# A change to a kernel

A Trainium2 kernel in Tile. Each change is traced through the code before it is run; then its result is given, and at the end why.

## The inputs

From the reference program:

~~~python
D_MODEL = 1024
BATCH = 1
SEQ = 1024
DEPTH = 1
N_MEM = 256
D_MIX = D_MODEL
ML_HEADS = 4
ML_DH = D_MIX // 2 // ML_HEADS
ML_W = ML_HEADS * ML_DH
ML_CHUNK = 64
CONV_W = 4
FX_HEADS = 8
FX_DH = (D_MIX - ML_W) // FX_HEADS
FX_W = FX_HEADS * FX_DH
Q_BLOCK = 128
X_HEADS = 4
X_DH = D_MODEL // X_HEADS
D_FF = 4 * D_MODEL
EPS = 1e-6
IN_SIZES = (2 * ML_W, ML_W, ML_W, ML_HEADS, ML_HEADS, FX_W, FX_W, FX_W, FX_HEADS)
IN_COLS = 4 * ML_W + 2 * ML_HEADS + 3 * FX_W + FX_HEADS
kernel_name = "hymba_mlstm_fox_hybrid"
_drawn_inputs = setup_inputs
def setup_inputs(seed: int = 0) -> dict:
    key = jax.random.key(seed)
    ks = jax.random.split(key, 24)
    f32 = jnp.float32
    def w(k, shape, fan_in):
        return jax.random.normal(k, shape, f32) * (fan_in ** -0.5)
    def gain(k, shape):
        return 1.0 + 0.1 * jax.random.normal(k, shape, f32)
    def small(k, shape):
        return 0.01 * jax.random.normal(k, shape, f32)
    return {
        "x": jax.random.normal(ks[0], (BATCH, SEQ, D_MODEL), f32),
        "mem": jax.random.normal(ks[1], (BATCH, N_MEM, D_MODEL), f32),
        "ln1": gain(ks[2], (DEPTH, D_MODEL)),
        "w_in": w(ks[3], (DEPTH, D_MODEL, IN_COLS), D_MODEL),
        "ml_conv_w": w(ks[4], (DEPTH, CONV_W, 2 * ML_W), CONV_W),
        "ml_conv_b": small(ks[5], (DEPTH, 2 * ML_W)),
        "ml_b_i": small(ks[6], (DEPTH, ML_HEADS)),
        "ml_b_f": 3.0 + 0.1 * jax.random.normal(ks[7], (DEPTH, ML_HEADS), f32),
        "ml_norm": gain(ks[8], (DEPTH, ML_W)),
        "fx_b_f": 3.0 + 0.1 * jax.random.normal(ks[9], (DEPTH, FX_HEADS), f32),
        "w_out": w(ks[10], (DEPTH, D_MIX, D_MODEL), D_MIX),
        "ln_x": gain(ks[11], (DEPTH, D_MODEL)),
        "ln_mem": gain(ks[12], (DEPTH, D_MODEL)),
        "w_xq": w(ks[13], (DEPTH, D_MODEL, D_MODEL), D_MODEL),
        "w_xkv": w(ks[14], (DEPTH, D_MODEL, 2 * D_MODEL), D_MODEL),
        "w_xo": w(ks[15], (DEPTH, D_MODEL, D_MODEL), D_MODEL),
        "ln2": gain(ks[16], (DEPTH, D_MODEL)),
        "w_ff1": w(ks[17], (DEPTH, D_MODEL, D_FF), D_MODEL),
        "w_ff2": w(ks[18], (DEPTH, D_FF, D_MODEL), D_FF),
        "ln_f": gain(ks[19], (D_MODEL,)),
    }
def setup_inputs(seed=0):
    import zlib
    import numpy as np
    out = dict(_drawn_inputs(seed))
    spreads = {}
    factors = {'ml_conv_b': 8.0,
     'ml_b_i': 64.0,
     'ml_b_f': 30.192,
     'fx_b_f': 31.696,
     'ln_x': 5.23,
     'ln_mem': 3.704}
    for name, (base, spread) in spreads.items():
        noise = np.random.default_rng([zlib.crc32(name.encode()), seed]).standard_normal(out[name].shape)
        drawn = base * np.exp(spread * noise) if base else spread * noise
        out[name] = __import__('jax').numpy.asarray(drawn.astype(out[name].dtype))
    for name, factor in factors.items():
        out[name] = (out[name] * factor).astype(out[name].dtype)
    return out
~~~

## The kernel

This version passes the check below. Parts that the changes do not touch are left out, as marked.

~~~python
from contextlib import ExitStack, contextmanager
import numpy as np
import concourse.bass as bass
import concourse.tile as tile
from concourse import mybir
from concourse._compat import with_exitstack
F32 = mybir.dt.float32
F32R = mybir.dt.float32r
AF = mybir.ActivationFunctionType
ALU = mybir.AluOpType
PSUM = bass.MemoryType.PSUM
DRAM = bass.MemoryType.DRAM
COMPUTE = (mybir.EngineType.PE, mybir.EngineType.Activation, mybir.EngineType.DVE, mybir.EngineType.Pool)
P = 128
T = 1024
TH = 512
D = 1024
KT = D // P
NM = 256
MLH = 4
FXH = 8
FXD = 64
# ... lines 23 to 35 left out
def hybrid_layer(ctx: ExitStack, tc: tile.TileContext, a: dict, out: bass.AP):
    nc = tc.nc
    v, s, g = nc.vector, nc.scalar, nc.gpsimd
    pool = ctx.enter_context(tc.tile_pool(name="sb", bufs=1))
    psum = ctx.enter_context(tc.tile_pool(name="ps", bufs=1, space=PSUM))
    dram = ctx.enter_context(tc.tile_pool(name="dr", bufs=1, space=DRAM))
# ... lines 42 to 45 left out
    def sb(tag, shape, bufs, dt=F32):
        return pool.tile(shape, dt, tag=tag, name=name(tag), bufs=bufs)
    def act(dt=F32R):
        return sb("act", [P, 8, TH], 7, dt)
    def quarters(dt=F32):
        t = act(dt).rearrange("p (i a) b -> p i (a b)", i=4)
        return [t[:, i] for i in range(4)]
    BUFS = dict(a=1, b=2, c=2, d=2, e=2, f=2, p=2, y=1)
    def w4(shape=(P, 1024), dt=F32):
        t = sb("w4", [P, 1024], 5, dt)[: shape[0]]
        return t.rearrange("p (a b) -> p a b", b=shape[2]) if len(shape) == 3 else t
    def z4():
        return sb("z4", [P, T + 3], 2)
    def w2(tag, n=512, dt=F32, p=P):
        return sb("r_" + tag, [P, 512], BUFS[tag], dt)[:p, :n]
# ... lines 61 to 63 left out
    def ps_tile(tag):
        return psum.tile([P, 512], F32, tag=tag, name=name(tag), bufs=PBUFS[tag])
    def sc():
        return ps_tile("sc")
    def tp():
        return ps_tile("tp")
    def ov_():
        return ps_tile("ov")
    turn = [0]
    banks = ["mm", "tp", "m2", "tp"]
    def mm():
        tag = banks[turn[0] % len(banks)]
        turn[0] += 1
        return ps_tile(tag)
    def const(n, shape, dt=F32):
        return pool.tile(shape, dt, tag=n, name=n, bufs=1)
    load = nc.sync.dma_start
# ... lines 81 to 91 left out
    vec = const("vec", [P, a["vec"].shape[1]])
    busy = ov_()
    for _ in range(15):
        nc.tensor.matmul(busy[:, :P], ident, ident, start=True, stop=True)
    def split(hi, lo, src, scale=None):
        if scale is None:
            s.activation(hi, src, AF.Copy)
            return v.tensor_tensor(out=lo, in0=src, in1=hi.bitcast(F32), op=ALU.subtract)
# ... lines 100 to 105 stand in the diff
    def in_order(engines=COMPUTE):
        traced = nc.cur_bb.bb.instructions
        last = traced[-1]
        yield
        start = next(k for k in reversed(range(len(traced))) if traced[k] is last) + 1
        for i in traced[start:]:
            if i.engine not in engines:
                continue
# ... lines 114 to 121 left out
    def rotate(*tags):
        spare[tags] = spare.get(tags, -1) + 1
        return w2(tags[spare[tags] % len(tags)])
    def weights(src, n=1024):
        return weight_parts(weight_load(src, n))
    def weight_load(src, n=1024):
        raw = sb("wr", [P, 1024], 2)[:, :n]
        load(raw, src)
        return raw
    def weight_parts(raw):
        n = raw.shape[1]
        hi = sb("wh", [P, 1024], 3, F32R)[:, :n]
        lo = sb("wl", [P, 1024], 3, F32R)[:, :n]
        split(hi, lo, raw)
        return hi, lo
    def mm3(ps, w, x, first, last, more=False):
        nc.tensor.matmul(ps, w[1], x[0], start=first, stop=False, skip_group_check=more)
        nc.tensor.matmul(ps, w[0], x[1], start=False, stop=False, skip_group_check=more)
        nc.tensor.matmul(ps, w[0], x[0], start=False, stop=last, skip_group_check=more)
    def both(pair, f):
        return f(pair[0]), f(pair[1])
    def rsqrt_cols(out_, sums, scale, n, over=None):
# ... lines 144 to 162 left out
    def square_sum(acc, x, first, by=s, add=v):
# ... lines 164 to 170 left out
    def rsqrt_sums(acc, r, nt, parts=1, bank=None, over=None):
        ps = (bank or ov_)()
        for t in range(nt):
            for e in range(parts):
                at = (e * nt + t) * P
                nc.tensor.matmul(ps[:, t : t + 1], acc[:, at : at + P], ones, start=e == 0, stop=e == parts - 1)
        rsqrt_cols(r, ps[:, :nt], 1.0 / D, nt, over)
    def rsqrt_row(acc, r, nt, parts=1, bank=None, over=None):
# ... lines 179 to 183 left out
    def to_row(dst, cols, n, at, bank=None):
        ps = (bank or ov_)()
# ... lines 186 to 190 left out
    row = const("row", [P, T])
    rcol = const("rcol", [P, 8])
    def proj(w, x, tiles, kn=KT, order=None, into=None):
        wv = both(w, lambda t: t.rearrange("p (k c) -> p k c", k=kn))
        for half, n in order or [(hf, n) for n in range(tiles) for hf in range(2)]:
            ps = mm() if into is None else into
            for k in range(kn):
                mm3(ps, both(wv, lambda t: t[:, k, n * P : (n + 1) * P]), both(x[half], lambda t: t[:, k]), k == 0, k == kn - 1)
            yield n, half, ps
    VEC = {}
    at = 0
    for n_, w_ in (("ln1", 8), ("ln_x", 8), ("ln_mem", 8), ("ln2", 8), ("ln_f", 8), ("conv_w", 32), ("conv_b", 8), ("ml_norm", 4), ("b_i", 1), ("b_f", 1)):
        VEC[n_] = at
# ... lines 204 to 209 left out
    def mem_prepare():
        acc = w2("b")
        for i in range(KT // 2):
            raw = w2("ffde"[i])
# ... lines 214 to 216 left out
            hi = w2("p", dt=F32R)
            for e in range(2):
                c = slice(e * NM, e * NM + NM)
                gain = vec[:, VEC["ln_mem"] + 2 * i + e :][:, 0:1]
                split(hi[:, c], raw[:, c].bitcast(F32R), raw[:, c], gain)
            for x in nc.cur_bb.bb.instructions[traced:]:
                if i > 1 and x.engine == mybir.EngineType.Activation:
                    tc.add_manual_dep(
                        x,
                        last_evicted.name,
                        mybir.DependencyInfo(mybir.DependencyClass.NoSync, mybir.DependencyReason.DATA),
                        reason="behind the first values",
                    )
            for p_, t in enumerate((hi.bitcast(F32), raw)):
                load(hmd[:, p_, 2 * i : 2 * i + 2], t.rearrange("p (k c) -> p k c", k=2))
        rsqrt_sums(acc, rcol_m, 2, 2)
    xa = act(F32)
# ... lines 234 to 245 stand in the diff
    def load_x(hf, k):
        load(xs[hf][k], a["x"][:, k, hf * TH : hf * TH + TH])
    raws = [sb("wr", [P, 1024], 2) for _ in range(2)]
    wg_raw = z4()[:, : KT * 16].rearrange("p (k c) -> p k c", k=KT)
    for k in range(KT):
        if k == 1:
            load(wg_raw, a["w_gate"])
        if k % 2 == 0:
            c = slice(k % 4 * 256, k % 4 * 256 + 512)
            load(raws[k // 4][:, c], a["w_mv"][0, k // 4, :, c])
        load_x(0, k)
    for k in range(KT):
        load_x(1, k)
    GC = 16
    WV = 256 + GC
    ws = [(sb("wh", [P, 1024], 3, F32R), sb("wl", [P, 1024], 3, F32R)) for _ in range(2)] + [(w4(dt=F32R), z4()[:, :1024].bitcast(F32R))]
    ws = [both(w, lambda z: z[:, : n * WV].rearrange("p (k c) -> p k c", k=n)) for w, n in zip(ws, (3, 3, 2))]
    tiles = [[ps_tile(t)[:, :WV] for t in ts] for ts in (("mm", "tp", "m2", "tp"), ("sc", "sc", "sc"))]
# ... lines 264 to 282 left out
    GW = 12
    z, e, q, lf = (small[:, i:j].rearrange("p (t c) -> p t c", c=c) for i, j, c in ((0, 128, GC), (128, 224, GW), (224, 320, GW), (320, 416, GW)))
    def first_sink(hf, t):
        ps = tiles[hf][t]
# ... lines 287 to 324 left out
    tiles[1].append(ps_tile("mm")[:, :WV])
# ... lines 326 to 331 left out
    def row_first():
        to_row(row, rcol, 8, rowd[0:1])
    ps = ov_()
    for to, n_, b in ((0, 4, "b_i"), (4, GW, "b_f")):
# ... lines 336 to 339 left out
    s.activation(e, e, AF.Exp, scale=-1.0)
# ... lines 341 to 346 left out
    steps, cum, rel, run = (t[:GW] for t in quarters())
    on = w4((GW, T))
# ... lines 349 to 354 left out
    def gate_rows():
        ips = []
        for hf in range(2):
            ps = mm()
            for j in range(4):
                nc.tensor.transpose(ps[:GW, j * P : (j + 1) * P], lf[:, 4 * hf + j], ident)
            s.activation(steps[:, hf * TH : hf * TH + TH], ps[:GW], AF.Copy)
        for hf in range(2):
            ips.append(mm())
            for j in range(4):
                nc.tensor.transpose(ips[hf][:MLH, j * P : (j + 1) * P], z[:, 4 * hf + j, 0:MLH], ident)
        v.tensor_tensor_scan(out=cum, data0=on, data1=steps, initial=0.0, op0=ALU.mult, op1=ALU.add)
        for hf in range(2):
            c = slice(hf * TH, hf * TH + TH)
            v.tensor_tensor(out=rel[0:MLH, c], in0=ips[hf][:MLH], in1=cum[0:MLH, c], op=ALU.subtract)
        v.tensor_tensor_scan(out=run[0:MLH], data0=rel[0:MLH], data1=rel[0:MLH], initial=0.0, op0=ALU.max, op1=ALU.max)
        top = steps
        v.tensor_tensor(out=top[0:MLH], in0=cum[0:MLH], in1=run[0:MLH], op=ALU.add)
        neg = on
        v.tensor_scalar(out=neg[0:MLH], in0=run[0:MLH], scalar1=-1.0, scalar2=None, op0=ALU.mult)
        load(rows, neg[0:MLH])
        load(rels, rel[0:MLH, :TH])
    def gate_cols():
        for dst, src in ((gcol, rel), (emc, steps)):
            tps = ov_()
            for j in range(8):
                nc.tensor.transpose(tps[:, j * MLH : (j + 1) * MLH], src[0:MLH, j * P : (j + 1) * P], ident[:MLH, :MLH])
            s.activation(dst.rearrange("p a b -> p (a b)"), tps[:, : 8 * MLH], AF.Copy if dst is gcol else AF.Exp, scale=1.0 if dst is gcol else -1.0)
        cut = (w4(dt=F32R)[:GW], w4(dt=F32R)[:GW])
        for sign in range(2):
# ... lines 385 to 418 stand in the diff
        load(cols[:, 0:1], rows[hd : hd + 1, TH - 1 : TH].broadcast_to([P, 1]))
# ... lines 420 to 430 stand in the diff
        split(kh, kl, kt)
# ... lines 432 to 444 stand in the diff
    def carry(hd, q, y, m1, c, n_):
        e = w2("c")
        load(e, rows[hd : hd + 1, TH:].broadcast_to([P, TH]))
        s.activation(e, e, AF.Exp, bias=m1)
        ps = mm()
# ... lines 450 to 460 stand in the diff
        sqs = col("sqs", 8)
        for hf in range(2):
            nmb = w2("a")
            load(nmb, rows[hd : hd + 1, hf * TH : hf * TH + TH].broadcast_to([P, TH]))
            num = ov_()
            acc = den1 if hf else w2("b")
            last = 4 * hf + 3
            for j in range(4 * hf, last + 1):
                d0 = j - 4 * hf
                c0 = min(d0 * P, 256)
                sp = sc()
                ks = both(k, lambda z: z[:, j * P : (j + 1) * P])
                mm3(sp[:, c0:], ks, both(q, lambda z: z[:, hf * TH + c0 : hf * TH + TH]), True, True)
                wt = acc if j == 0 else w2("c")
                s.activation(wt[:, c0:], nmb[:, c0:], AF.Exp, bias=gcol[:, j, hd : hd + 1])
                n_ = d0 * P + P - c0
                g.affine_select(out=wt[:, c0 : c0 + n_], in_=wt[:, c0 : c0 + n_], pattern=[[1, n_]], compare_op=ALU.is_ge, fill=0.0, base=c0 - d0 * P, channel_multiplier=-1)
                v.scalar_tensor_tensor(out=wt[:, c0:], in0=sp[:, c0:], scalar=float(P) ** -0.5, in1=wt[:, c0:], op0=ALU.mult, op1=ALU.mult)
                wh, wl = w2("d", dt=F32R), w2("e", dt=F32R)
# ... lines 480 to 486 stand in the diff
                nsb = num1
                v.tensor_tensor(out=nsb, in0=num, in1=nsb, op=ALU.add)
                s.activation(sq, nsb, AF.Square)
            else:
                nsb = w2("f")
                s.activation(nsb, num, AF.Copy)
                s.activation(sq, num, AF.Square)
            ps = sc()
# ... lines 495 to 498 left out
            nums.append(nsb)
# ... lines 500 to 506 left out
        yield
        for hf in range(2):
            fb = w2("a")
            at = facd[hd : hd + 1]
            if hf == 0:
                to_row(fb, fac, 8, at, sc)
            else:
                load(fb, at[:, TH:].broadcast_to([P, TH]))
            yield
            y = nums[hf]
            v.scalar_tensor_tensor(out=y, in0=y, scalar=vec[:, VEC["ml_norm"] + hd : VEC["ml_norm"] + hd + 1], in1=fb, op0=ALU.mult, op1=ALU.mult)
            v.scalar_tensor_tensor(out=y, in0=og[:, hf * TH : hf * TH + TH], scalar=1.0, in1=y, op0=ALU.add, op1=ALU.mult)
            yh, yl = w2("y", dt=F32R), y.bitcast(F32R)
            split(yh, yl, y, 0.5)
# ... lines 521 to 573 stand in the diff
    for _ in range(2):
        t = act().rearrange("p a b -> p (a b)").rearrange("p (i c) -> p i c", i=4)
        for at_, i in ((0, 3), (96, 2)):
            g.memset(t[at_ : at_ + 32, 2:4].bitcast(F32), 0.0)
            g.memset(t[at_ : at_ + 2, i].bitcast(F32), 1.0)
        stacks.append(t)
    coming = []
    def fx_load(hd):
        n, e = divmod(hd, 2)
        hs = stacks[hd % 2]
        rng = slice(e * FXD, e * FXD + FXD)
        even, odd, mid = slice(0, P, 2), slice(1, P, 2), slice(32, 32 + FXD)
        for rows_, i, which, part in ((even, 0, 0, 0), (odd, 0, 0, 1), (even, 1, 1, 0), (odd, 1, 1, 0), (mid, 2, 0, 0), (mid, 3, 1, 1)):
            coming.append((hs[rows_, i], fqk[which, part, n, rng, :]))
        for at_, i, sign in ((0, 2, 0), (96, 3, 1)):
            coming.append((hs[at_ : at_ + 2, i], decay[sign, :, MLH + hd, :]))
    def fx_step():
        if coming:
            dst, src = coming.pop(0)
            load(dst.bitcast(F32), src)
    class Tile:
        def __init__(self, hd, i, pt):
            self.hd, self.i, self.pt = hd, i, pt
            self.wid = (i + 1) * P
            self.parts = [(c0, min(c0 + TH, self.wid)) for c0 in range(0, self.wid, TH)]
            self.mxs, self.dens = col("mx", 2), col("den", 2)
            self.ps = []
        def score(self, e):
            qs, kh, qs2, kl = (stacks[self.hd % 2][:, i] for i in range(4))
# ... lines 603 to 609 left out
        def top(self, e):
# ... lines 611 to 613 left out
            else:
                v.tensor_tensor_reduce(
# ... lines 616 to 618 left out
                    scale=-1.0,
# ... lines 620 to 622 left out
                    accum_out=self.mxs[:, e : e + 1],
# ... lines 624 to 628 left out
        def scale(self):
            den = self.dens[:, 0:1]
            if len(self.parts) > 1:
                v.scalar_tensor_tensor(out=den, in0=den, scalar=self.mxs[:, 0:1], in1=self.dens[:, 1:2], op0=ALU.mult, op1=ALU.add)
            v.reciprocal(den, den)
            for e, c in enumerate(self.parts):
                x = self.pt[:, slice(*c)]
                g.tensor_scalar(out=x, in0=x, scalar1=den, scalar2=self.mxs[:, 0:1] if e + 1 < len(self.parts) else 1.0, op0=ALU.mult, op1=ALU.mult)
    cut_turn = [0]
    class Values:
        def __init__(self, hd, hf, j, pts, fv, ov):
            self.hd, self.hf, self.j, self.pts, self.fv, self.ov = hd, hf, j, pts, fv, ov
            self.d0 = max(0, j - 4 * hf)
            self.last = j == 4 * hf + 3
        def turn(self):
# ... lines 644 to 659 left out
        def add(self):
            c0 = min(self.d0 * P, 256)
            for t in self.p[::-1]:
                nc.tensor.matmul(self.ov[:, c0:], self.fv[:, self.j], t[:, c0:], start=self.j == 0 and t is self.p[1], stop=self.last and t is self.p[0])
# ... lines 664 to 677 left out
        hi, lo = w2("y", dt=F32R), om[hf].bitcast(F32R)
# ... lines 679 to 685 left out
        for hd in range(FXH):
# ... lines 687 to 703 left out
    def value_steps():
        fvs = {0: fv_load(0)}
        for hd in range(FXH):
            if hd == FXH - 1:
                mix_fx_in()
            for hf in range(2):
                ov = ov_()
# ... lines 711 to 721 left out
    def key_unit(n):
        def run(ws):
            w = both(ws[0], lambda t: t.rearrange("p (k c) -> p k c", k=KT))
            ps = mm()
            for k in range(KT):
                mm3(ps[:, :NM], both(w, lambda t: t[:, k]), (hm[:, 0, k], hm[:, 1, k]), k == 0, k == KT - 1)
                yield 1.8, k == KT - 1, lambda: sink(ps)
        def sink(ps):
            t = rotate(*ROOM).rearrange("p (e c) -> p e c", e=2)
            v.tensor_tensor(out=t[:, 1], in0=ps[:, :NM], in1=row_m, op=ALU.mult)
            def store():
                split(t[:, 0].bitcast(F32R), t[:, 1].bitcast(F32R), t[:, 1])
                return lambda: void(load(kxd[n // 2, :, :, n % 2], t))
            return store
        return [a["w_xk"][n]], run
    def value_unit(hd):
        def run(ws):
            ws = [both(w, lambda t: t.rearrange("p (k c) -> p k c", k=4)) for w in ws]
            for t in range(2):
                ps = mm()[:, :NM]
                for k in range(KT):
                    x = (hm[:, 0, k, t * P : (t + 1) * P], hm[:, 1, k, t * P : (t + 1) * P])
                    mm3(ps, x, both(ws[k // 4], lambda z: z[:, k % 4]), k == 0, k == KT - 1)
                    yield 1.8, k == KT - 1, lambda: sink(t, ps)
        def sink(t, ps):
            o = rotate(*ROOM).bitcast(F32R).rearrange("p (e c) -> p e c", e=2)
            split(o[:, 0], o[:, 1], ps, rcol_m[:, t : t + 1])
            return lambda: void(load(vxd[hd, :, :, t], o.bitcast(F32)))
# ... lines 750 to 754 left out
        for _ in range(KX):
# ... lines 756 to 763 left out
    def mix_step():
        if pieces:
            dst, src = pieces.pop(0)
# ... lines 767 to 770 left out
    def out_unit(hf, n):
        def run(ws):
            while n == 0 and pieces:
                mix_step()
            if n == 4 and hf == 0:
                mix_in(1)
            if hf == 0 or n + 1 < KT:
                x_in(hf + (n + 1) // KT, (n + 1) % KT)
            x = xs.pop((hf, n))
            w = both(ws[0], lambda t: t.rearrange("p (k c) -> p k c", k=MLH + KX))
            ps = mm()
            for k in range(MLH + KX):
                mm3(ps, both(w, lambda t: t[:, k]), mixes[hf][k], k == 0, k == MLH + KX - 1)
                yield 2.6, k == MLH + KX - 1, lambda: sink(x, ps)
        def sink(x, ps):
# ... lines 786 to 793 stand in the diff
    raws_, ages, cuts_, halves, last_raw = [], [], {}, [0], []
    now = [0, 0, False]
    def raw_load():
        n = len(raws_)
        if n < len(sources):
            src = sources[n][1]
            raw = sb("wr", [P, 1024], 2)[:, : src.shape[-1]]
            last_raw[:] = [load(raw, src)]
            raws_.append(raw)
            ages.append(now[1])
    def cut_half():
        n, e = divmod(halves[0], 2)
        raw = raws_[n]
        c = raw.shape[-1]
        if e == 0:
            cuts_.setdefault(sources[n][0], []).append(tuple(sb(t, [P, 1024], 3, F32R)[:, :c] for t in ("wh", "wl")))
        hi, lo = cuts_[sources[n][0]][-1]
# ... lines 811 to 826 left out
        for u, (srcs, run) in enumerate(units):
# ... lines 828 to 836 left out
    parts, steps_, fill = score_parts(), value_steps(), filler()
# ... lines 838 to 841 left out
    def slot(values, until):
        with in_order((*COMPUTE, mybir.EngineType.SP) if values or until else COMPUTE):
# ... lines 844 to 846 left out
            closing = bool(ended)
# ... lines 848 to 886 left out
            while spent[0] < until:
                step = next(fill, None)
                if step is None:
                    break
                spent[0] += step[0]
                if step[1]:
                    late.append(step[2])
                    break
            if until and cut_next() and spent[0] + 6 < until:
                cut_next()
        return x
    fx_load(0)
    fx_load(1)
    while coming:
        fx_step()
    for i in range(LEAD_):
# ... lines 903 to 915 stand in the diff
        if n == 2:
            cut_for(0)
    while adds or late or ended or stores:
        n += 1
        slot(False, (n - DELAY) * RATE)
    now[2] = True
    for step in fill:
        cut_next()
        late.extend([step[2]] if step[1] else [])
        late.extend(filter(None, [late.pop(0)()] if late else []))
    while late:
        late.extend(filter(None, [late.pop(0)()]))
    banks[:] = ["mm", "tp", "m2", "tp"]
    h2 = act(), act()
    x1_accs = [w2("b"), w2("b")]
# ... lines 931 to 933 left out
    def full_sink(n, hf, ps):
# ... lines 935 to 938 left out
        done = load(x1d[hf, :, n], t)
# ... lines 940 to 948 left out
    for n0 in (0, 4):
        ws = [weights(a["w_out_b"][n0 // 2 + i], 6 * P) for i in range(2)]
        for hf in range(2):
# ... lines 952 to 1004 left out
    for at, (hd, i) in enumerate(x_jobs):
# ... lines 1006 to 1012 left out
        r2, r1 = x_raws[hd]
        x11, x12, x21, x22 = r1[:, :TH], r1[:, TH:], r2[:, :TH], r2[:, TH:]
# ... lines 1015 to 1018 left out
        hi, lo = (sb(t, [P, 1024], 3, F32R) for t in ("wh", "wl"))
# ... lines 1020 to 1029 left out
    def query_blocks(hd):
        q = [q_room(kk) for kk in range(2)]
        u, t = w2("f"), w2("f")
        u12, u22, p1 = u[:, :256], u[:, 256:], t[:, :256]
        held = {}
        def give(kk, e, x):
            split(*both(q[kk], lambda t: t[:, e * 256 : e * 256 + 256]), x, 1.0 / 16.0)
        def add(out_, ps, x):
            v.tensor_tensor(out=out_, in0=ps, in1=x, op=ALU.add)
        for n, i in enumerate(X_ORDER):
            while x_prep and x_first[x_prep[0]] <= 7 * hd + n + X_LEAD:
                left_query(*x_prep.pop(0))
            at_ = {1: "mm", 2: "mm", 5: "m2", 3: "m2", 6: "sc", 7: "sc", 4: "sc"}[i]
# ... lines 1043 to 1066 left out
    def cross_head(hd, hf, q, oh, ol):
# ... lines 1068 to 1075 left out
        den, rden, mxc = col("den", 4), col("rden", 4), col("mx", 4)
# ... lines 1077 to 1095 left out
        for kk in range(2):
            n = 2 * hd + kk
            ov = ov_()
# ... lines 1099 to 1101 left out
    x2d = dram.tile([P, KT // 2, 2, 2, TH], F32, name="x2d")
    ys, free = [[], []], []
    def y_next(hf):
        if not free:
            n = len(ys[0]) + len(ys[1])
            if n < 10:
                x = w4()
                free.extend((x[:, :TH], x[:, TH:]))
            else:
                free.append(w2("def"[(n - 10) % 3]))
        ys[hf].append(free.pop(0))
    NB = 8
    ORDER = ("11", "t1", "t3", "t2", "21", "t4", "22")
    right = [dram.tile([7, P, 2, 2, TH], F32, name=f"right{b}") for b in range(NB - 1)]
    plain = dram.tile([4, P, 2, 2, TH], F32, name="plain")
    cycle = ("sc", "mm", "tp", "sc", "m2", "tp", "sc", "ov")
# ... lines 1118 to 1125 stand in the diff
    H = {}
    def raw_pair(p_, n0, n1):
        raws = [sb("wr", [P, 1024], 2) if p_ % 2 else z4()[:, :1024] for _ in range(2)]
        if p_ > 1:
            n0, n1 = n1, n0
        for raw, n in zip(raws, (n0, n1)):
            load(raw, a["w_ff1"][n])
        return raws[::-1] if p_ > 1 else raws
    todo = [(b, k, 4 * b + k, 4 * b + 2 + k) for b in range(NB) for k in range(2)]
    cuts = {}
    def left_up(p_, group):
        if group == 0:
            raws[p_] = raw_pair(p_, *todo[p_][2:])
        r1, r2 = raws[p_]
        x11, x12, x21, x22 = r1[:, :TH], r1[:, TH:], r2[:, :TH], r2[:, TH:]
        hi, lo = (sb(t, [P, 1024], 3, F32R) for t in ("wh", "wl"))
        split(hi, lo, (r1, r2, r1)[group])
        if group == 0:
            h22, l22 = (w2(t, dt=F32R) for t in ("bc" if p_ else "ay"))
            split(h22, l22, x22)
            cuts[p_, 4] = both((h22, l22), lambda t: t.rearrange("p (k c) -> p k c", k=4))
            by = g if p_ > 1 else v
# ... lines 1148 to 1161 left out
    for p_ in range(2, NP - 2):
# ... lines 1163 to 1166 left out
    for at, (p_, i) in enumerate(jobs):
# ... lines 1168 to 1174 left out
    def cut_h(c, hf, ks=range(4)):
        k0 = 4 if c in ("21", "22", "t4") else 0
# ... lines 1177 to 1190 left out
        ps = bank()
# ... lines 1192 to 1194 left out
        for _ in range(2):
            v.tensor_tensor(out=inv[:, c], in0=inv[:, c], in1=rcol[:, c], op=ALU.mult)
    def first_half(n):
        for _, _, ps in proj(weights(a["w_xo"][n]), os_, 1, order=[(0, 0)]):
# ... lines 1199 to 1207 left out
    whole = act(), act()
    os_.append([Rows(enumerate(t[:, n] for n in range(KT))) for t in whole])
    for hd in range(XH):
# ... lines 1211 to 1218 left out
        for _ in cross_head(hd, 0, q, *os_[0]):
# ... lines 1220 to 1224 left out
    for hd in range(XH):
# ... lines 1226 to 1240 left out
        for _ in steps:
# ... lines 1242 to 1244 left out
    H.update({c: h_tile() for c in ("t1", "t2")})
# ... lines 1246 to 1251 left out
        for _, _, ps in proj(w, os_, 1, order=[(1, 0)]):
# ... lines 1253 to 1257 left out
    parts = [[ys[hf][4 * i + k] for k in range(4)] for i in range(2) for hf in range(2)]
# ... lines 1259 to 1271 left out
        def __init__(self, p_):
            self.p_ = p_
            self.u = {}
        def add(self, out_, ps, x):
            v.tensor_tensor(out=out_, in0=ps, in1=x, op=ALU.add)
        def run(self, i, l):
            r = H[RIGHTS[i]]
            at_ = {1: "a", 2: "a", 5: "c", 3: "c", 6: "b", 7: "b", 4: "b"}[i]
            if i in (1, 5, 6):
                setattr(self, at_, bank())
            ps = getattr(self, at_)
            for k in range(4):
                mm3(ps, both(l, lambda t: t[:, k]), both(r, lambda t: t[:, k]), i in (1, 5, 6) and k == 0, k == 3, True)
            u = self.u
            if i == 1:
                self.p1 = w2("p") if 1 < self.p_ < NP - 2 else row[:, TH * (self.p_ % 2) :][:, :TH]
                s.activation(self.p1, ps, AF.Copy)
            elif i == 2:
                u["11"] = rotate("a", "y") if self.p_ > 1 else w2("p")
                squared(u["11"], ps)
            elif i == 5:
                t = w4()
                u["22"], self.t1 = t[:, :TH], t[:, TH:]
                self.add(u["22"], ps, self.p1)
            elif i in (6, 3):
                if "12" not in u:
                    u["12"] = w2("f")
                    self.add(u["12"], ps, self.p1)
                else:
                    self.add(u["12"], ps, u["12"])
                    squared(u["12"], u["12"])
            elif i == 7:
                self.add(u["22"], ps, u["22"])
                squared(u["22"], u["22"])
            elif i == 4:
                u["21"] = self.p1
                self.add(u["21"], ps, u["21"])
                squared(u["21"], u["21"])
    def put(dst, x):
        hi = rotate("d", "e").bitcast(F32R)
# ... lines 1312 to 1316 left out
        t1 = pair.t1
# ... lines 1318 to 1335 left out
    after = [None]
    def left(src):
        q = sb("wr", [P, 1024], 2)
        after[0] = load(q, src)
        q = q.rearrange("p (q c) -> p q c", q=4)
        q21, q11, q12, q22 = (q[:, i] for i in range(4))
        sums = z4()[:, :1024].rearrange("p (q c) -> p q c", q=4)
# ... lines 1343 to 1347 left out
        hs, ls = (sb(t, [P, 1024], 3, F32R).rearrange("p (q c) -> p q c", q=4) for t in ("wh", "wl"))
# ... lines 1349 to 1354 left out
    for at, (p_, i) in enumerate(jobs):
        prepare(at)
        for _ in range(2 if at < 2 else 1):
# ... lines 1358 to 1367 left out
        pair = pairs.setdefault(p_, Pair(p_))
# ... lines 1369 to 1387 left out
        i, hf = ((1, 1), (0, 1), (1, 0), (0, 0))[at]
# ... lines 1389 to 1406 left out
        for i, hf in ((0, 1), (1, 0)):
            g.tensor_tensor(out=x[:, i, hf], in0=x[:, i, hf], in1=x[:, 1, 1], op=ALU.add)
    for at, (b, m) in enumerate(steps):
# ... lines 1410 to 1422 left out
        x11, x12, x21, x22 = (x[:, i, j] for i in range(2) for j in range(2))
        held = {}
        for i, of, y, op in ((1, 1, x22, ALU.add), (5, 5, x22, ALU.add), (7, 7, x22, ALU.add), (6, 6, x22, ALU.add), (2, 1, x11, ALU.add), (4, 5, x21, ALU.subtract), (3, 7, x12, ALU.subtract)):
# ... lines 1426 to 1446 left out
        raw = weight_load(a["w_ff2"][i])
# ... lines 1448 to 1458 left out
        ps = bank()
# ... lines 1460 to 1480 left out
        parts = 1 if wid == TH else 2
# ... lines 1482 to 1502 left out
        for _ in ending:
# ... lines 1504 to 1508 left out
    w_in = f("w_in")[0]
# ... lines 1510 to 1513 left out
    quarters = lambda w: np.ascontiguousarray(w.reshape(2, 2, 128, -1, 2, 128)[[0, 0, 1, 1], :, :, :, [1, 0, 0, 1]].transpose(3, 2, 0, 1, 4)).reshape(-1, 128, 1024)
    pad = lambda x: np.pad(x, (0, 128 - x.size))[:, None]
    vec = np.concatenate(
        [vc(f(n).reshape(-1)) for n in ("ln1", "ln_x", "ln_mem", "ln2", "ln_f")]
        + [f("ml_conv_w")[0].reshape(4, 8, 128).transpose(2, 1, 0).reshape(128, 32)]
        + [vc(f("ml_conv_b")[0]), vc(f("ml_norm")[0]), pad(f("ml_b_i")[0]), pad(np.concatenate([f("ml_b_f")[0], f("fx_b_f")[0]]))],
        axis=1,
    )
# ... lines 1522 to 1552 left out
~~~

## The check

Each version is built for the chip and then run in the instruction-level simulator with its race detector on. The run must end, and the outputs must be finite and agree with the reference within bounds. A version can fail by a data race, a semaphore race, a deadlock, NaN or inf, wrong values, a read of memory that it has not written, or a refusal by the build. The simulator fills memory that was never written with NaN and refuses most reads of bytes that still belong to an earlier tile. Tile gives a tile its slot at its first write; tiles of one tag take their slots in the order in which the code first writes them, while other ready work may be reordered; a deadlock over slots is found when the kernel is built.

## Change 1, to the kernel above

~~~diff
--- before.py
+++ after.py
@@ -100,6 +100,8 @@
         else:
             s.activation(hi, src, AF.Copy, scale=scale)
             return v.scalar_tensor_tensor(out=lo, in0=src, scalar=scale, in1=hi.bitcast(F32), op0=ALU.mult, op1=ALU.subtract)
+    def sub(out_, x, y, by=v):
+        by.tensor_tensor(out=out_, in0=x, in1=y, op=ALU.subtract)
     spare = {}
     last_of = {}
     @contextmanager
@@ -234,12 +236,11 @@
     xb = act(F32)
     xs = [[t[:, k] for k in range(KT)] for t in (xa, xb)]
     h = [(act(), act()), (act(), act())]
-    mv = (act(), act())
-    def mv_of(hd, t):
-        return mv[hd // 2][:, t, hd % 2 * 256 : hd % 2 * 256 + 256]
+    mvd = dram.tile([MLH, P, 8, 2 * P], F32, name="mvd")
     def mv_sink(t, c, ps):
-        o = mv[c][:, t].rearrange("p (h e c) -> p h e c", h=2, e=2)
+        o = rotate("b", "p", "c").bitcast(F32R).rearrange("p (h e c) -> p h e c", h=2, e=2)
         split(o[:, :, 0], o[:, :, 1], ps.rearrange("p (h c) -> p h c", h=2), rcol[:, t : t + 1])
+        load(mvd[2 * c : 2 * c + 2, :, t].rearrange("h p c -> p h c"), o.bitcast(F32).rearrange("p h e c -> p h (e c)"))
     def load_x(hf, i):
         for k in range(4 * i, 4 * i + 4):
             load(xs[hf][k], a["x"][:, k, hf * TH : hf * TH + TH])
@@ -385,34 +386,31 @@
             split(cut[0], cut[1], cum, 1.0 - 2.0 * sign)
             for p_ in range(2):
                 load(decay[sign, p_], cut[p_].bitcast(F32))
-    def token_major(w_src, sink, cs=(0, 1), between={}):
-        for c in cs:
-            ws = [both(weights(w_src[c, i]), lambda t: t.rearrange("p (k c) -> p k c", k=4)) for i in range(2)]
-            for t in range(8):
-                if t in between:
-                    between[t]()
-                hf, tt = divmod(t, 4)
-                ps = mm()[:, 0:256]
-                for k in range(KT):
-                    x = both(h[hf], lambda z: z[:, k, tt * P : (tt + 1) * P])
-                    mm3(ps, x, both(ws[k // 4], lambda z: z[:, k % 4]), k == 0, k == KT - 1)
-                sink(t, c, ps)
-    def conv_silu(n, hi, lo):
-        w = weights(a["w_in"][n])
-        z = z4()
-        g.memset(z[:, 0:3], 0.0)
-        for _, hf, ps in proj(w, h, 1):
-            v.tensor_tensor(out=z[:, 3 + hf * TH : 3 + hf * TH + TH], in0=ps, in1=row[:, hf * TH : hf * TH + TH], op=ALU.mult)
-        y = z4()[:, :T]
+    def token_units(w_src, sink, c):
+        ws = [both(weights(w_src[c, i]), lambda t: t.rearrange("p (k c) -> p k c", k=4)) for i in range(2)]
+        for t in range(8):
+            hf, tt = divmod(t, 4)
+            ps = mm()[:, 0:256]
+            for k in range(KT):
+                x = both(h[hf], lambda z: z[:, k, tt * P : (tt + 1) * P])
+                mm3(ps, x, both(ws[k // 4], lambda z: z[:, k % 4]), k == 0, k == KT - 1)
+            sink(t, c, ps)
+            yield
+    kqd = dram.tile([MLH, 2, 2, P, T], F32, name="kqd")
+    ogd = dram.tile([MLH, P, T], F32, name="ogd")
+    def conv_silu(z, which, hd):
+        n = MLH * which + hd
+        y = w4()
         cw = VEC["conv_w"] + 4 * n
-        v.tensor_scalar(out=y, in0=z[:, 0:T], scalar1=vec[:, cw : cw + 1], scalar2=vec[:, VEC["conv_b"] + n : VEC["conv_b"] + n + 1], op0=ALU.mult, op1=ALU.add)
+        s.activation(y, z[:, 0:T], AF.Identity, scale=vec[:, cw : cw + 1], bias=vec[:, VEC["conv_b"] + n : VEC["conv_b"] + n + 1])
         for j in range(1, 4):
             v.scalar_tensor_tensor(out=y, in0=z[:, j : j + T], scalar=vec[:, cw + j : cw + j + 1], in1=y, op0=ALU.mult, op1=ALU.add)
         t = z[:, 0:T]
         s.activation(t, y, AF.Tanh, scale=0.5)
         v.scalar_tensor_tensor(out=y, in0=t, scalar=1.0, in1=y, op0=ALU.add, op1=ALU.mult)
-        split(hi, lo, y, 0.5)
-        return y
+        split(t.bitcast(F32R), y.bitcast(F32R), y, 0.5)
+        load(kqd[hd, which, 0], t)
+        load(kqd[hd, which, 1], y)
     def weigh(hd):
         cols = col("m", 8, 1)
         yw = w2("b")
@@ -420,11 +418,15 @@
         load(yw, rels[hd : hd + 1].broadcast_to([P, TH]))
         s.activation(yw, yw, AF.Exp, bias=cols[:, 0:1])
         return cols, yw
-    def carried(hd, y, cols, yw):
+    def whole(parts, hf):
+        t = w2("p")
+        c = slice(hf * TH, hf * TH + TH)
+        g.tensor_tensor(out=t, in0=parts[0][:, c].bitcast(F32), in1=parts[1][:, c].bitcast(F32), op=ALU.add)
+        return t
+    def carried(hd, y, values, cols, yw):
         m0, m1, n_ = (cols[:, i : i + 1] for i in range(3))
-        v.tensor_tensor_reduce(out=yw, in0=y[:, :TH], in1=yw, scale=0.5 * float(P) ** -0.5, scalar=0.0, op0=ALU.mult, op1=ALU.add, accum_out=n_)
-        kt = mm() if hd else sc()
-        turn[0] += hd == 0
+        v.tensor_tensor_reduce(out=yw, in0=y, in1=yw, scale=float(P) ** -0.5, scalar=0.0, op0=ALU.mult, op1=ALU.add, accum_out=n_)
+        kt = mm()
         for j in range(4):
             nc.tensor.transpose(kt[:, j * P : (j + 1) * P], yw[:, j * P : (j + 1) * P], ident)
         kh, kl = w2("d", dt=F32R), w2("e", dt=F32R)
@@ -432,13 +434,12 @@
         ps = mm()
         for j in range(4):
             for t in (kl, kh):
-                nc.tensor.matmul(ps[:, 0:256], t[:, j * P : (j + 1) * P], mv_of(hd, j), start=j == 0 and t is kl, stop=j == 3 and t is kh)
+                nc.tensor.matmul(ps[:, 0:256], t[:, j * P : (j + 1) * P], values(j), start=j == 0 and t is kl, stop=j == 3 and t is kh)
         c32 = w2("c", P)
         s.activation(c32, ps[:, P : 2 * P], AF.Copy)
         v.tensor_tensor(out=c32, in0=ps[:, 0:P], in1=c32, op=ALU.add)
         c2 = w2("p", 2 * P, F32R)
         hi, lo = c2[:, 0:P], c2[:, P:]
-        v.tensor_scalar(out=n_, in0=n_, scalar1=0.5, scalar2=None, op0=ALU.mult)
         v.tensor_scalar(out=m1, in0=m0, scalar1=-1.0, scalar2=None, op0=ALU.mult)
         split(hi, lo, c32)
         return m1, (hi, lo), n_
@@ -450,11 +451,11 @@
         mm3(ps, c, both(q, lambda t: t[:, TH:]), True, True)
         num, den = w2("f"), w2("b")
         v.tensor_tensor(out=num, in0=ps, in1=e, op=ALU.mult)
-        v.scalar_tensor_tensor(out=den, in0=y[:, TH:], scalar=n_, in1=e, op0=ALU.mult, op1=ALU.mult)
+        v.scalar_tensor_tensor(out=den, in0=y, scalar=n_, in1=e, op0=ALU.mult, op1=ALU.mult)
         return num, den
     mix = dram.tile([2, 2, P, KT, TH], F32, name="mix")
     facd = dram.tile([MLH, T], F32, name="facd")
-    def ml_head(hd, q, k, og, num1, den1):
+    def ml_head(hd, q, k, values, og, num1, den1):
         fac = col("fac", 8)
         nums = []
         dens = col("dens", 8)
@@ -480,7 +481,7 @@
                 split(wh[:, c0:], wl[:, c0:], wt[:, c0:])
                 if j:
                     g.tensor_tensor(out=acc[:, c0:], in0=wt[:, c0:], in1=acc[:, c0:], op=ALU.add)
-                vj = mv_of(hd, j)
+                vj = values(j)
                 mm3(num[:, c0:], (vj[:, :P], vj[:, P:]), (wh[:, c0:], wl[:, c0:]), d0 == 0, j == last)
             sq = w2("c")
             if hf:
@@ -521,53 +522,201 @@
             load(mix[hf, 0, :, hd], yh.bitcast(F32))
             load(mix[hf, 1, :, hd], yl.bitcast(F32))
     fqk = dram.tile([2, 2, 4, P, T], F32, name="fqk")
-    def fx_project(which, n):
-        w = weights(a["w_in"][12 + 4 * which + n])
-        for _, hf, ps in proj(w, h, 1):
-            lo = w2("p")
-            v.scalar_tensor_tensor(out=lo, in0=ps, scalar=1.0 if which else FXD ** -0.5, in1=row[:, hf * TH : hf * TH + TH], op0=ALU.mult, op1=ALU.mult)
-            hi = w2("p", dt=F32R)
-            split(hi, lo.bitcast(F32R), lo)
-            load(fqk[which, 0, n, :, hf * TH : hf * TH + TH], hi.bitcast(F32))
-            load(fqk[which, 1, n, :, hf * TH : hf * TH + TH], lo)
     fvd = dram.tile([FXH, P, 8, 2 * FXD], F32, name="fvd")
     def fv_sink(t, c, ps):
         o = rotate("b", "p", "c").bitcast(F32R).rearrange("p (h e c) -> p h e c", h=4, e=2)
         split(o[:, :, 0], o[:, :, 1], ps.rearrange("p (h c) -> p h c", h=4), rcol[:, t : t + 1])
         load(fvd[4 * c : 4 * c + 4, :, t].rearrange("h p c -> p h c"), o.bitcast(F32).rearrange("p h e c -> p h (e c)"))
     closing = iter(())
-    def ml_project(hd):
-        qk = quarters(F32R) if hd % 2 else [w4(dt=F32R) for _ in range(4)]
-        q, k = qk[:2], qk[2:]
-        weighed = weigh(hd)
-        yk = conv_silu(MLH + hd, *k)
-        next(closing, None)
-        fx_project(0, hd)
-        next(closing, None)
-        state = carried(hd, yk, *weighed)
-        next(closing, None)
-        yq = conv_silu(hd, *q)
-        fx_project(1, hd)
-        sums = carry(hd, q, yq, *state)
-        og = w4()
-        for _, hf, ps in proj(weights(a["w_in"][8 + hd]), h, 1):
-            o = og[:, hf * TH : hf * TH + TH]
-            v.tensor_tensor(out=o, in0=ps, in1=row[:, hf * TH : hf * TH + TH], op=ALU.mult)
-            s.activation(o, o, AF.Tanh, scale=0.5)
-        return q, k, og, *sums
     banks[:] = ["tp", "m2", "tp", "sc", "mm", "sc", "sc"]
     turn[0] = 0
-    token_major(a["w_mv"], mv_sink, (1,), {2: row_first, 4: gate_rows})
+    for t, _ in enumerate(token_units(a["w_mv"], mv_sink, 1)):
+        if t == 1:
+            row_first()
+        if t == 3:
+            gate_rows()
     gate_cols()
-    banks[:] = ["mm", "tp", "m2", "tp"]
     with tc.issue_after(last_sum.ins):
         mem_prepare()
-    ready = ml_project(0)
+    I_RIGHT = {}
+    for c, hf, k0 in (("11", 0, 0), ("21", 0, 4), ("22", 1, 4)):
+        I_RIGHT[c] = [both(h[hf], lambda t: t[:, k0 + k]) for k in range(4)]
+    for c in ("t1", "t2", "t3"):
+        t = act()
+        I_RIGHT[c] = [(t[:, k], t[:, 4 + k]) for k in range(4)]
+    I_RIGHT["t4"] = [(t[:, :TH], t[:, TH:]) for t in (w4(dt=F32R) for _ in range(4))]
+    def in_right(k):
+        x = {}
+        for c, tag, hf, n in (("11", "d", 0, k), ("12", "e", 1, k), ("22", "f", 1, 4 + k), ("21", "p", 0, 4 + k)):
+            x[c] = w2(tag)
+            load(x[c], a["x"][:, n, hf * TH : hf * TH + TH])
+            s.activation(x[c], x[c], AF.Copy, scale=vec[:, VEC["ln1"] + n :][:, 0:1])
+        y = x["11"]
+        sub(y, x["12"], y)
+        split(*I_RIGHT["t1"][k], y)
+        sub(y, x["22"], y, g)
+        split(*I_RIGHT["t2"][k], y)
+        sub(x["12"], x["22"], x["12"], g)
+        split(*I_RIGHT["t3"][k], x["12"])
+        sub(y, y, x["21"], g)
+        split(*I_RIGHT["t4"][k], y)
+    for k in range(4):
+        in_right(k)
+    I_NAMES = {1: "11", 2: "21", 5: "t1", 6: "t2", 3: "22", 7: "t3", 4: "t4"}
+    i_cycle = ("sc", "mm", "tp", "sc", "m2", "tp", "sc", "ov")
+    def i_bank():
+        turn[0] += 1
+        return ps_tile(i_cycle[turn[0] % 8])
+    in_pairs = [("o", 0)]
     for hd in range(MLH):
-        closing = ml_head(hd, *ready)
+        in_pairs += [("kq", hd), ("fx", hd)]
+    in_pairs += [("o", 1)]
+    IP = len(in_pairs)
+    def in_tiles(kind, i):
+        return {"kq": (MLH + i, i), "fx": (12 + i, 16 + i), "o": (8 + 2 * i, 9 + 2 * i)}[kind]
+    in_both = lambda p_: [(q_, i) for i in I_NAMES for q_ in (p_, p_ + 1)]
+    in_jobs = in_both(0)
+    for p_ in range(2, IP - 2):
+        in_jobs += [(p_, 1)] + ([(p_ - 1, 4)] if p_ > 2 else []) + [(p_, i) for i in (5, 2, 6, 3, 7)]
+    in_jobs += [(IP - 2, 1), (IP - 3, 4)] + in_both(IP - 2)[1:]
+    I_GROUP = {1: 0, 2: 0, 5: 1, 6: 1, 7: 2, 3: 2}
+    in_first = {}
+    for at, (p_, i) in enumerate(in_jobs):
+        if i in I_GROUP:
+            in_first.setdefault((p_, I_GROUP[i]), at)
+    in_prep = sorted(in_first, key=in_first.get)
+    in_raws, in_cuts = {}, {}
+    def left_in(p_, group):
+        if group == 0:
+            in_raws[p_] = [weight_load(a["w_in"][n]) for n in reversed(in_tiles(*in_pairs[p_]))]
+        r2, r1 = in_raws[p_]
+        x11, x12, x21, x22 = r1[:, :TH], r1[:, TH:], r2[:, :TH], r2[:, TH:]
+        if group == 0:
+            h22, l22 = (w2(t, dt=F32R) for t in "bc")
+            split(h22, l22, x22)
+            in_cuts[p_, 4] = both((h22, l22), lambda t: t.rearrange("p (k c) -> p k c", k=4))
+        hi, lo = (sb(t, [P, 1024], 3, F32R) for t in ("wh", "wl"))
+        split(hi, lo, (r1, r2, r1)[group])
+        if group == 0:
+            by = g if p_ > 1 else v
+            by.tensor_tensor(out=x21, in0=x21, in1=x22, op=ALU.add)
+            sub(x22, x21, x11, by)
+            sub(x12, x12, x22, by)
+            sub(x11, h22.bitcast(F32), x22, by)
+            by.tensor_tensor(out=x11, in0=x11, in1=l22.bitcast(F32), op=ALU.add)
+        for e in range(2):
+            in_cuts[p_, ((1, 2), (5, 6), (7, 3))[group][e]] = both((hi, lo), lambda t: t[:, e * TH : e * TH + TH].rearrange("p (k c) -> p k c", k=4))
+    class InPair:
+        def __init__(self, kind, i):
+            self.kind, self.i = kind, i
+            self.u = {}
+            if kind == "kq":
+                self.z = [z4(), z4()]
+                for z in self.z:
+                    g.memset(z[:, 0:3], 0.0)
+        def room(self, c, *tags):
+            if self.kind == "kq":
+                hf = int(c[1]) - 1
+                self.u[c] = self.z[int(c[0]) - 1][:, 3 + hf * TH : 3 + hf * TH + TH]
+            else:
+                self.u[c] = rotate(*tags)
+            return self.u[c]
+        def row_of(self, c):
+            hf = int(c[1]) - 1
+            return row[:, hf * TH : hf * TH + TH]
+        def add(self, out_, ps, x):
+            v.tensor_tensor(out=out_, in0=ps, in1=x, op=ALU.add)
+        def run(self, i, l):
+            r = I_RIGHT[I_NAMES[i]]
+            at_ = {1: "a", 2: "a", 5: "c", 3: "c", 6: "b", 7: "b", 4: "b"}[i]
+            if i in (1, 5, 6):
+                setattr(self, at_, i_bank())
+            ps = getattr(self, at_)
+            for k in range(4):
+                mm3(ps, both(l, lambda t: t[:, k]), r[k], i in (1, 5, 6) and k == 0, k == 3, True)
+            u = self.u
+            if i == 1:
+                self.p1 = w2("p")
+                s.activation(self.p1, ps, AF.Copy)
+            elif i == 2:
+                v.tensor_tensor(out=self.room("11", "a", "y"), in0=ps, in1=self.row_of("11"), op=ALU.mult)
+                self.done("11")
+            elif i == 5:
+                self.add(self.room("22", "e"), ps, self.p1)
+            elif i in (6, 3):
+                if "12" not in u:
+                    self.add(self.room("12", "f"), ps, self.p1)
+                else:
+                    self.add(u["12"], ps, u["12"])
+                    self.scale("12")
+            elif i == 7:
+                self.add(u["22"], ps, u["22"])
+                self.scale("22")
+            elif i == 4:
+                if self.kind != "kq":
+                    u["21"] = self.p1
+                self.add(u["21"] if "21" in u else self.room("21"), ps, self.p1)
+                self.scale("21")
+        def scale(self, c):
+            g.tensor_tensor(out=self.u[c], in0=self.u[c], in1=self.row_of(c), op=ALU.mult)
+            self.done(c)
+        def done(self, c):
+            n, hf = int(c[0]) - 1, int(c[1]) - 1
+            x, at_ = self.u[c], slice(hf * TH, hf * TH + TH)
+            if self.kind == "o":
+                s.activation(x, x, AF.Tanh, scale=0.5)
+                load(ogd[2 * self.i + n, :, at_], x)
+            elif self.kind == "fx":
+                hi, lo = w2("d", dt=F32R), x.bitcast(F32R)
+                split(hi, lo, x, None if n else FXD ** -0.5)
+                load(fqk[n, 0, self.i, :, at_], hi.bitcast(F32))
+                load(fqk[n, 1, self.i, :, at_], x)
+            elif c in ("12", "21"):
+                conv_silu(self.z[n], 1 - n, self.i)
+    in_open = {}
+    for at, (p_, i) in enumerate(in_jobs):
+        while in_prep and in_first[in_prep[0]] <= at + 5:
+            left_in(*in_prep.pop(0))
+        pair = in_open.setdefault(p_, None) or InPair(*in_pairs[p_])
+        in_open[p_] = pair
+        pair.run(i, in_cuts.pop((p_, i)))
+        if i == 4:
+            del in_open[p_]
+    closing = iter(())
+    def ml_loads(hd):
+        qk = quarters(F32R)
+        for t, src in zip(qk, (kqd[hd, 1, 0], kqd[hd, 1, 1], kqd[hd, 0, 0], kqd[hd, 0, 1])):
+            load(t.bitcast(F32), src)
+        mv = [w4((P, 4, 256), F32R) for _ in range(2)]
+        for i, t in enumerate(mv):
+            load(t.bitcast(F32), mvd[hd, :, 4 * i : 4 * i + 4])
+        og = w4()
+        load(og, ogd[hd])
+        return qk[:2], qk[2:], lambda j: mv[j // 4][:, j % 4], og
+    banks[:] = ["mm", "tp", "m2", "tp"]
+    fv_steps = [t for c in range(2) for t in [token_units(a["w_fv"], fv_sink, c)]]
+    def fv_next(n):
+        while n and fv_steps:
+            try:
+                next(fv_steps[0])
+                n -= 1
+            except StopIteration:
+                fv_steps.pop(0)
+    for hd in range(MLH):
+        q, k, values, og = ml_loads(hd)
+        weighed = weigh(hd)
+        state = carried(hd, whole(k, 0), values, *weighed)
+        sums = carry(hd, q, whole(q, 1), *state)
+        next(closing, None)
+        fv_next(1)
+        next(closing, None)
+        fv_next(1)
+        closing_now = ml_head(hd, q, k, values, og, *sums)
+        next(closing, None)
+        closing = closing_now
         next(closing)
-        if hd < MLH - 1:
-            ready = ml_project(hd + 1)
+        fv_next(2)
+    fv_next(16)
     row_m = row[:, :NM]
     to_row(row_m, rcol_m, 2, rowd[1:2, :NM])
     stacks = []
@@ -786,8 +935,10 @@
             v.tensor_tensor(out=x, in0=ps, in1=x, op=ALU.add)
             return lambda: void(load(x1d[hf, :, n], x))
         return [a["w_out_a"][n]], run
-    units = []
+    units, early = [], []
     for n in range(XH):
+        if n == 2:
+            early, units = units, []
         units += [key_unit(2 * n), value_unit(n), key_unit(2 * n + 1)]
     units += [out_unit(hf, n) for hf in range(2) for n in range(KT)]
     sources = [(u, src) for u, (srcs, _) in enumerate(units) for src in srcs]
@@ -903,13 +1054,19 @@
         slot(False, 0)
         if i in (1, 11):
             next(closing, None)
-    token_major(a["w_fv"], fv_sink, between={4: lambda: next(closing, None)})
     hm = act().rearrange("p a b -> p (a b)").rearrange("p (e k c) -> p e k c", e=2, k=KT)
     load(hm.bitcast(F32), hmd)
+    for i, (srcs, run) in enumerate(early):
+        if i == 3:
+            next(closing, None)
+        for step in run([weights(src) for src in srcs]):
+            f = step[2] if step[1] else None
+            while f:
+                f = f()
     banks[:] = ["mm", "m2"]
     raw_load()
     raw_load()
-    RATE, DELAY = 4.6, 3
+    RATE, DELAY = 3.5, 3
     n = 0
     while slot(True, max(n - DELAY, 0) * RATE):
         n += 1
@@ -1118,8 +1275,6 @@
     def bank():
         turn[0] += 1
         return ps_tile(cycle[turn[0] % 8])
-    def sub(out_, x, y, by=v):
-        by.tensor_tensor(out=out_, in0=x, in1=y, op=ALU.subtract)
     def h_tile():
         t = act()
         return t[:, 0:4], t[:, 4:8]
~~~

### Trace

1. The diff, hunk by hunk:
   - `sub` moves up beside `split`.
   - `mv` (two `act` tiles) becomes DRAM `mvd`; `mv_sink` stages through tags b, p, c.
   - `token_major` becomes the generator `token_units`. `conv_silu` takes a `z4` tile, uses one `w4` and stores to `kqd`. `ogd` is new.
   - `carried`, `carry` and `ml_head` take `values` and `whole(...)` operands, the latter in tag p.
   - `fx_project` and `ml_project` go. A seven-product scheme comes: `I_RIGHT` (three `act`, four `w4`), `in_right` (tags d, e, f, p), `in_pairs`, `in_jobs`, `left_in` (tags wr, wh, wl, b, c), `InPair`, `ml_loads`, `fv_next`.
   - The first six units become `early`, run ahead of the filler, and RATE drops to 3.5.
   - The late `sub` is deleted.

2. `sub`. Its first use is now `in_right`, after the new definition, and the later feed-forward code sees the same name in the same function. This closes.

3. `mvd`. Who writes it before `ml_loads` reads it? `mv_sink(t, c, ps)` stores `mvd[2 * c : 2 * c + 2, :, t]`. For c=1 the calls come from `token_units(a["w_mv"], mv_sink, 1)` with t=0..7. For c=0 they sit in the left-out first pass, where w_mv half 0 is loaded. The staging shape [P, 512] viewed as h=2, e=2, c=128 matches 2 heads of 256 columns. The printed lines agree; the c=0 calls are not shown.

4. `act`, 7 slots. At `I_RIGHT` the live tiles are `h` (4), plus `xa`, `xb` and the `quarters()` of the gates. The last three have only earlier readers in code order, so t1, t2, t3 take their slots: 4 + 3 = 7. `ml_loads(0)` then takes the slot of a finished t tile. Heads 1 and 2 take the other two, and head 3 takes head 0's, whose q and k are read before the first `yield` of `ml_head`. No shortage.

5. `w4`, 5 slots. Four hold t4 and one rotates as `y` in `conv_silu`. In `ml_loads`, head 0 takes 3 and head 1 takes the 2 left plus a slot of head 0's `mv`, read in the first phase of `ml_head(0)`, already issued. Head 0's `og` is still live then: og0 + two mv + og1 = 4. That fits.

6. Generator steps. `ml_head` needs one `next` to the first yield and three more to finish. Each trip of the head loop gives the old generator three `next(closing, None)` before replacing it. Head 3 gets i=1, i=11 (if `LEAD_` reaches it, a left-out value) and i=3 in `early`, which holds 6 units. This agrees with the three calls of the earlier version.

7. Operand legality. `InPair.scale` runs on `g` with `self.u[c]` and `row`, both SBUF; the PSUM reads (`add`, the "11" product) are on `v`, and the copy of i=1 on `s`. GpSimd having no access to PSUM, as the Trainium skill states in its PSUM page, is respected.

8. `in_jobs`, by hand. `I_NAMES` iterates 1, 2, 5, 6, 3, 7, 4. `in_pairs` has 1 + 8 + 1 = 10 entries. `in_both(0)` gives indices 0..13: (0,1), (1,1), (0,2), (1,2), (0,5), (1,5), (0,6), (1,6), (0,3), (1,3), (0,7), (1,7), (0,4), (1,4).
   - `in_first` for pair 0: group 0 at 0, group 1 at 4, group 2 at 8.
   - For pair 1: 1, 5, 9.
   - `in_prep` therefore begins (0,0), (1,0), (0,1), (1,1), (0,2), (1,2).
   - At at=0 the loop `while in_prep and in_first[in_prep[0]] <= at + 5` issues the first four.

9. Does `wr` have room for that order? `weight_load` does `raw = sb("wr", [P, 1024], 2)`, two slots. `left_in(0, 0)` loads two tiles, r2 and r1 of pair 0, filling both. `left_in(1, 0)` loads two more. Their first write needs slots that pair 0 has released, and a tile is released only after all its accessors.
   - Pair 0's accessors: `split(hi, lo, (r1, r2, r1)[group])` reads r2 in `left_in(0, 1)` and r1 in `left_in(0, 2)`. Both calls come after `left_in(1, 0)`.

10. Can the later reads of pair 0 go ahead of the waiting load, since ready work may be reordered? They write fresh `wh` and `wl` tiles: `hi, lo = (sb(t, [P, 1024], 3, F32R) for t in ("wh", "wl"))`. Tiles of one tag get their first write in code order, and in `wh` that is (0,0), (1,0), (0,1), (1,1), (0,2). The `wh` tile of (1,0) is written by the split of pair 1's r1, which needs pair 1's load. So the chain is:
    - load of pair 1's r1 waits for a `wr` slot;
    - pair 0's r2 leaves its slot only after the split of (0,1), and pair 0's r1 only after that of (0,2);
    - the `wh` tile of (0,1) comes behind that of (1,0);
    - the split of (1,0) waits for the load of pair 1's r1.

    This is a closed cycle. The third `wh` slot does not help, because what is blocked is order and `wr`, not `wh` count.

11. Could another buffer take pair 1's raws? The feed-forward code has the same interleaved prologue, but its `raw_pair` chooses `sb("wr", [P, 1024], 2) if p_ % 2 else z4()[:, :1024]`, so two adjacent pairs sit in four slots. `left_in` has no such alternative: every pair goes through `weight_load`. The middle pairs (p_=2 to 7) have jobs 1, 5, 2, 6, 3, 7 with nothing between them but, from p_=3 on, job 4 of the pair before, which is not in `I_GROUP`, so their preparations (p,0), (p,1), (p,2) are consecutive and two slots are enough there. The tail `in_both(IP - 2)[1:]` interleaves pairs 8 and 9 again, with the same cycle.

12. Remaining places. `early` runs `weights(src)` for one or two sources before each unit, and both raws are consumed by the split at once; `value_unit` has two `wh` pairs of three slots. `fv_next(16)` drains the generators. The I_RIGHT "11", "21" and "22" operands read `h`, written before. Nothing there is met before the cycle of step 10.

13. Forecast. The data flow and slot counts of `act` and `w4` hold on the printed lines. The `wr` tag is asked to hold four live tiles in two slots, and `wh` first-write order ties the releases to the blocked load. It follows from the fixed code order, so it is met on every schedule, while the kernel is being built. A deadlock over slots is expected.

Verdict before the run: it deadlocks (chance of passing: 4 in 100).

### Result

The version deadlocked.

~~~text
DeadlockException: Deadlock detected!
Tile z4_183_1422 (needed by I-1424, InstMemset from kernel.py::616) is waiting for a slot of tag 'z4' of pool 'sb' (bufs=2); all of that tag's slots are held by z4_136_1044, z4_137_1045.
Tile wr_124_1004 (needed by I-1005, InstDMACopy from kernel.py::131) is waiting for a slot of tag 'wr' of pool 'sb' (bufs=2); all of that tag's slots are held by wr_118_987, wr_119_989.
Tile c_m_392_2810 (needed by I-2812, InstDMACopy from kernel.py::417) is waiting for a slot of tag 'c_m' of pool 'sb' (bufs=1); all of that tag's slots are held by c_m_312_2446.
If the tiles on a line above must be live at the same time, raise bufs= for their tag or give some of them another tag.
  line 1703, in kernel: with tile.TileContext(nc, schedule_with_timeline_sim=True) as tc:
~~~

## Trying a fix

Step 10's cycle: wr_124, the load at line 131, waits for pair 1 while pair 0 holds wr_118 and wr_119; the z4 and c_m lines likely follow from it. Adjacent pairs must stop interleaving. Separately, "21" needs A22(B21-T2), but `in_right` builds T2-B21.

~~~diff
--- before.py
+++ after.py
@@ -559,5 +559,5 @@
         sub(x["12"], x["22"], x["12"], g)
         split(*I_RIGHT["t3"][k], x["12"])
-        sub(y, y, x["21"], g)
+        sub(y, x["21"], y, g)
         split(*I_RIGHT["t4"][k], y)
     for k in range(4):
@@ -575,9 +575,8 @@
     def in_tiles(kind, i):
         return {"kq": (MLH + i, i), "fx": (12 + i, 16 + i), "o": (8 + 2 * i, 9 + 2 * i)}[kind]
-    in_both = lambda p_: [(q_, i) for i in I_NAMES for q_ in (p_, p_ + 1)]
-    in_jobs = in_both(0)
-    for p_ in range(2, IP - 2):
-        in_jobs += [(p_, 1)] + ([(p_ - 1, 4)] if p_ > 2 else []) + [(p_, i) for i in (5, 2, 6, 3, 7)]
-    in_jobs += [(IP - 2, 1), (IP - 3, 4)] + in_both(IP - 2)[1:]
+    in_jobs = []
+    for p_ in range(IP):
+        in_jobs += [(p_, 1)] + ([(p_ - 1, 4)] if p_ else []) + [(p_, i) for i in (5, 2, 6, 3, 7)]
+    in_jobs += [(IP - 1, 4)]
     I_GROUP = {1: 0, 2: 0, 5: 1, 6: 1, 7: 2, 3: 2}
     in_first = {}
~~~

Every pair now prepares its three groups before the next pair loads, at the head and at the tail, so two wr slots serve. Tag b has two slots and p two, enough for job 4 of one pair behind job 1 of the next. The 70 jobs stay. The sign follows from the product expansion. The risk is a second fault in the head loop or in left-out lines that the build never reached. Chance of passing: 66 in 100.

The patched version gave wrong values.

~~~text
output 0 (1, 1024, 1024): relative error 7.812e-01 (under 2e-2 is asked for); farthest at (0, 1007, 915): 3.590394973754883 for -2.0153493881225586
~~~

### A second try, on top of the first

The first try removed the deadlock: the build ends and the simulator runs, so a fault it hid now shows as relative error 7.812e-01. For a "kq" pair `in_tiles` gives `(MLH + i, i)`. `left_in` reverses the loads, so r1 is tile MLH + i, the keys, and product row 1 lands in `z[0]`. `done` calls `conv_silu(self.z[n], 1 - n, self.i)`: n = 0 gives which 1, `n = MLH * which + hd`, and a store to `kqd[hd, 1]`. Index 1 therefore holds keys, index 0 queries. `ml_loads` reads `kqd[hd, 1]` into `qk[:2]`, returned as q, and `kqd[hd, 0]` into k. Every head then swaps query and key in its scores, its carried state and its denominator. The loads must take index 0 first; `conv_silu` also picks the filter by which, so it must stay.

~~~diff
--- before.py
+++ after.py
@@ -685,5 +685,5 @@
     def ml_loads(hd):
         qk = quarters(F32R)
-        for t, src in zip(qk, (kqd[hd, 1, 0], kqd[hd, 1, 1], kqd[hd, 0, 0], kqd[hd, 0, 1])):
+        for t, src in zip(qk, (kqd[hd, 0, 0], kqd[hd, 0, 1], kqd[hd, 1, 0], kqd[hd, 1, 1])):
             load(t.bitcast(F32), src)
         mv = [w4((P, 4, 256), F32R) for _ in range(2)]
~~~

With index 0 loaded first, q holds the queries and k the keys, as in the earlier `ml_project`. Shapes, tile counts and the order of first writes do not change, so no slot risk is added. The seven products, recounted, give all four quarters with the corrected sign of "t4", and the indices of `ogd`, `fqk` and `mvd` agree. What remains is an error in left-out lines or a further slip in the values. Chance of passing: 80 in 100.

The patched version passed the check.

The passing run shows that no deadlock remains. The two runs differ only in the `kqd` order, so they confirm the swap as a fault. The "t4" sign rests on algebra, as no run tested it alone; nothing ran on a chip. The patch cures the faults and gives up the interleaving of pairs 0 and 1 and of 8 and 9. "Adjacent pairs must stop interleaving" is too strong: two more `wr` slots would also break this cycle, if the memory had room for them.

## Why change 1 failed

Tiles of one tag are first written in code order, as the check states, so a release that lies behind a first write which itself waits for that release never comes. Before the change, these projections went through `weights`, which split each raw in full right after its load. The second fault has its own rule: a DRAM tile must be read by the index under which it was stored. Before, `ml_project` handed q and k over directly, as tiles.

On a chip. The build stops while the instructions are being ordered, so no program exists and nothing reaches a chip.

The trace in hindsight. Steps 9 and 10 decided the deadlock, and the message bears them out. Its `z4` and `c_m` lines, which the trace did not predict, are consequences of the same block.

Step 13 is false in "The data flow ... hold on the printed lines": q and k are swapped between `conv_silu` and `ml_loads`, as the second try found, and T4 has the wrong sign for a product that is added. The deadlock hid both.

Step 6's "three calls of the earlier version" holds for heads 0 to 2 only. For the last head the `between` entry of `token_major` called `next(closing, None)` once for c=0 and once for c=1, besides the calls at i=1 and i=11. Step 3 rested on left-out c=0 calls and step 6 on `LEAD_`. Step 11's tail cycle was not reached by a run; the patched version has no interleaved tail.

To carry over. When a job list interleaves two work items, count the tiles of each tag that both hold between first write and last read, and compare with `bufs`. Then check whether the releasing reads write another tag behind the blocked item. Where values now pass through DRAM, match each store's index with its load's.
